# A change to a kernel

A Trainium2 kernel in raw Bass. Each change is traced through the code before it is run; then its result is given, and at the end why.

## The inputs

From the reference program:

~~~python
D_MODEL = 1024
BATCH = 1
SEQ = 256
DEPTH = 1
HEAD_DIM = 64
MOBA_HEADS = 8
MOBA_BLOCK = 256
MOBA_TOPK = 3
MOBA_Q_CHUNK = 16
SWA_Q_HEADS = 8
SWA_KV_HEADS = 2
SWA_WINDOW = 128
MEM_LEN = 256
XATTN_HEADS = 4
XATTN_HEAD_DIM = 128
N_GROUPS = 4
EXPERTS_PER_GROUP = 8
EXPERT_TOPK = 2
D_EXPERT = 256
RMS_EPS = 1e-6
NEG = -1e30
MOBA_WIDTH = MOBA_HEADS * HEAD_DIM
SWA_Q_WIDTH = SWA_Q_HEADS * HEAD_DIM
SWA_KV_WIDTH = SWA_KV_HEADS * HEAD_DIM
IN_SPLITS = (MOBA_WIDTH, MOBA_WIDTH, MOBA_WIDTH,
             SWA_Q_WIDTH, SWA_KV_WIDTH, SWA_KV_WIDTH,
             D_MODEL, D_MODEL)
IN_WIDTH = sum(IN_SPLITS)
kernel_name = "hybrid_moba_swa_gated_hiermoe"
_drawn_inputs = setup_inputs
def setup_inputs(seed: int = 0) -> dict:
    key = jax.random.key(seed)
    ks = jax.random.split(key, 24)
    L, D = DEPTH, D_MODEL
    f32 = jnp.float32
    nrm = lambda k, shape, fan_in: jax.random.normal(k, shape, f32) * (fan_in ** -0.5)
    gain = lambda k, shape: 1.0 + 0.02 * jax.random.normal(k, shape, f32)
    return {
        "x": jax.random.normal(ks[0], (BATCH, SEQ, D), f32),
        "mem": jax.random.normal(ks[1], (BATCH, MEM_LEN, D), f32),
        "mix_norm_g": gain(ks[2], (L, D)),
        "w_in": nrm(ks[3], (L, D, IN_WIDTH), D),
        "moba_out_w": nrm(ks[4], (L, MOBA_WIDTH, D), MOBA_WIDTH),
        "swa_out_w": nrm(ks[5], (L, SWA_Q_WIDTH, D), SWA_Q_WIDTH),
        "swa_sinks": 0.5 * jax.random.normal(ks[6], (L, SWA_Q_HEADS), f32),
        "mix_out_w": nrm(ks[7], (L, D, D), D),
        "xattn_norm_g": gain(ks[8], (L, D)),
        "mem_norm_g": gain(ks[9], (L, D)),
        "xattn_wq": nrm(ks[10], (L, D, XATTN_HEADS * XATTN_HEAD_DIM), D),
        "xattn_wkv": nrm(ks[11], (L, D, 2 * XATTN_HEADS * XATTN_HEAD_DIM), D),
        "xattn_wo": nrm(ks[12], (L, XATTN_HEADS * XATTN_HEAD_DIM, D), XATTN_HEADS * XATTN_HEAD_DIM),
        "ffn_norm_g": gain(ks[13], (L, D)),
        "router_group_w": nrm(ks[14], (L, D, N_GROUPS), D),
        "router_group_b": 0.01 * jax.random.normal(ks[15], (L, N_GROUPS), f32),
        "router_expert_w": nrm(ks[16], (L, D, N_GROUPS * EXPERTS_PER_GROUP), D),
        "router_expert_b": 0.01 * jax.random.normal(ks[17], (L, N_GROUPS * EXPERTS_PER_GROUP), f32),
        "expert_w_gate": nrm(ks[18], (L, N_GROUPS, EXPERTS_PER_GROUP, D, D_EXPERT), D),
        "expert_w_up": nrm(ks[19], (L, N_GROUPS, EXPERTS_PER_GROUP, D, D_EXPERT), D),
        "expert_w_down": nrm(ks[20], (L, N_GROUPS, EXPERTS_PER_GROUP, D_EXPERT, D), D_EXPERT),
        "final_norm_g": gain(ks[21], (D,)),
    }
def setup_inputs(seed=0):
    import zlib
    import numpy as np
    out = dict(_drawn_inputs(seed))
    spreads = {}
    factors = {'xattn_norm_g': 8.0,
     'mem_norm_g': 8.0,
     'router_group_b': 200.0,
     'router_expert_b': 42.488,
     'final_norm_g': 20.814,
     'ffn_norm_g': 8.0}
    for name, (base, spread) in spreads.items():
        noise = np.random.default_rng([zlib.crc32(name.encode()), seed]).standard_normal(out[name].shape)
        drawn = base * np.exp(spread * noise) if base else spread * noise
        out[name] = __import__('jax').numpy.asarray(drawn.astype(out[name].dtype))
    for name, factor in factors.items():
        out[name] = (out[name] * factor).astype(out[name].dtype)
    return out
~~~

## The kernel

This version passes the check below. Parts that the changes do not touch are left out, as marked.

~~~python
from contextlib import ExitStack
import concourse.bass as bass
from concourse import mybir
P = 128
def hybrid_layer(nc, x, mem, mix_norm_g, w_in, moba_out_w, swa_out_w, swa_sinks, mix_out_w, xattn_norm_g,
                 mem_norm_g, xattn_wq, xattn_wkv, xattn_wo, ffn_norm_g, router_group_w, router_group_b,
                 router_expert_w, router_expert_b, expert_w_gate, expert_w_up, expert_w_down,
                 final_norm_g, out):
    F32, F32R = mybir.dt.float32, mybir.dt.float32r
    I32, U32 = mybir.dt.int32, mybir.dt.uint32
    ALU, ACT, AX = mybir.AluOpType, mybir.ActivationFunctionType, mybir.AxisListType
    T, D = x.shape[1], x.shape[2]
    TT, KD = T // P, D // P
    HD, HEADS, WINDOW = 64, 8, 128
    PAIRS = HEADS // 2
    XH = 4
    XSCALE = float(P) ** -0.5
    NG, EPG = expert_w_gate.shape[1], expert_w_gate.shape[2]
    NE, FE = NG * EPG, expert_w_gate.shape[4]
    KF = FE // P
    WIN = 32
    QE = P // WIN
    QUADS = NE // QE
    ROUNDS = T // WIN
    EPS, NEG, BIG = 1e-6, -1e30, -3e38
    UNLISTED = 1000
    CW = 256
    HK = 4
    SK = T + WINDOW
# ... lines 30 to 36 left out
    def both_halves(w, col):
        return [w[:, h * HK:(h + 1) * HK, col:col + CW] for h in range(2)]
    halves, kinds = [], []
    for c in range(17):
        kinds.append(["qa", "qa", "ka", "ka", "va", "va", "qb", "qb", "kvb"][c] if c < 9 else "gate")
        halves += both_halves(win, c * CW)
    for m in range(4):
# ... lines 44 to 50 left out
        kinds.append("xo")
        halves += [wo[:, :, (2 * m + h) * CW:(2 * m + h + 1) * CW] for h in range(2)]
    NC, NH = len(kinds), len(halves)
    at = {k: kinds.index(k) for k in kinds}
    last = {k: NC - 1 - kinds[::-1].index(k) for k in kinds}
    ON_DVE = {"merge": 1, "mix": 1, "xo": 2}
    def evac_count(c):
        if kinds[c] in ON_DVE:
            return sum(ON_DVE.get(k, 0) for k in kinds[:c + 1])
        return sum(k not in ON_DVE for k in kinds[:c + 1])
    NW, NS = 3, 3
    GU_CHUNKS, MOE_CHUNKS = KD, KD + KF * 2
    BODY_QUADS = 4
    BODIES, BODY_CHUNKS = QUADS // BODY_QUADS, BODY_QUADS * MOE_CHUNKS
    SLOTS = 24
    def slot_of_chunk(i):
        return i % SLOTS
    def loads_of_slot(s):
        return sum(slot_of_chunk(i) == s for i in range(BODY_CHUNKS))
    def landed(i, body):
        s = slot_of_chunk(i)
        nth = sum(slot_of_chunk(n) == s for n in range(i))
        return body * (32 * loads_of_slot(s)) + 32 * (nth + 1)
    def previous_user(i):
        users = [n for n in range(BODY_CHUNKS) if slot_of_chunk(n) == slot_of_chunk(i)]
        return users[users.index(i) - 1] if users.index(i) else users[-1] - BODY_CHUNKS
    RUN = 4
    KH = KD // RUN
    wg_v = expert_w_gate[0].rearrange("g e (h p r) f -> h p (g e) (r f)", p=P, r=RUN)
    wu_v = expert_w_up[0].rearrange("g e (h p r) f -> h p (g e) (r f)", p=P, r=RUN)
    wd_v = expert_w_down[0].rearrange("g e (k p) d -> k p (g e) d", p=P)
    ctx = ExitStack()
    with ctx:
        place = [(nc.sbuf_base + 63) // 64 * 64]
        def region(nbytes):
            place[0] += nbytes
            assert place[0] <= nc.sbuf_usable_end
            return place[0] - nbytes
        def sb(name, shape, dt, offset=None):
            n = 4
            for s in shape[1:]:
                n *= s
            offset = region((n + 31) // 32 * 32) if offset is None else offset
            return nc.alloc_sbuf_tensor_at(name, shape, dt, offset=offset)
        slot_at = [region(8192) for _ in range(8)]
        mem_at = region(8192)
        mem_raw = sb("mem_raw", [P, TT, D], F32, mem_at)
# ... lines 98 to 100 left out
        r3 = region(16384)
        gates = sb("gates", [P, 2 * KD, T], F32, r3)
        wr = sb("wr", [P, KD, NG + NE], F32, r3)
        mix_at = region(16384)
        mixT_hi = sb("mixT_hi", [P, 2 * PAIRS, T], F32R, mix_at)
        mixT_lo = sb("mixT_lo", [P, 2 * PAIRS, T], F32R, mix_at + 8192)
        h2T_hi = sb("h2T_hi", [P, KD, T], F32R, mix_at)
        h2T_lo = sb("h2T_lo", [P, KD, T], F32R, mix_at + 8192)
        r2 = region(16384)
        qa = sb("qa", [P, PAIRS, T], F32, r2)
        ka = sb("ka", [P, PAIRS, T], F32, r2 + 4096)
        va = sb("va", [P, TT, HEADS * HD], F32, r2 + 8192)
        qb = sb("qb", [P, PAIRS, T], F32, r2 + 12288)
        memT_hi = sb("memT_hi", [P, KD, T], F32R, r2)
        memT_lo = sb("memT_lo", [P, KD, T], F32R, r2 + 8192)
        sc_at = region(8192)
        scores = sb("scores", [P, 2, 2, SK], F32, sc_at)
        g_rows = sb("g_rows", [4 * KD, P], F32, sc_at)
        xprob = sb("xprob", [P, XH, TT, T], F32, sc_at)
        w_at = region(NW * HK * CW * 4)
        w_raw = sb("w_raw", [P, NW, HK, CW], F32, w_at)
        spare_at = region(4096)
        ring_at = [region(8192) for _ in range(NS)]
        w_hi = [sb(f"w_hi{b}", [P, HK, CW], F32R, a) for b, a in enumerate(ring_at)]
        w_lo = [sb(f"w_lo{b}", [P, HK, CW], F32R, a + 4096) for b, a in enumerate(ring_at)]
        r1 = region(16384)
        hT_hi = sb("hT_hi", [P, KD, T], F32R, r1)
        hT_lo = sb("hT_lo", [P, KD, T], F32R, r1 + 8192)
        mgT_hi = sb("mgT_hi", [P, KD, T], F32R, r1)
        mgT_lo = sb("mgT_lo", [P, KD, T], F32R, r1 + 8192)
        oxT_hi = sb("oxT_hi", [P, XH, T], F32R, r1)
        oxT_lo = sb("oxT_lo", [P, XH, T], F32R, r1 + 8192)
        xpT = sb("xpT", [P, 2, 2 * T], F32, r1 + 4096)
        h3T = [sb(f"h3T{u}", [P, 2, T], F32, r1 + (4096, 6144, 12288, 14336)[u]) for u in range(4)]
        xres_at = region(8192)
        xres = sb("xres", [P, TT, D], F32, xres_at)
        slot_at += [mem_at, r3, r3 + 8192, mix_at, mix_at + 8192, r2, r2 + 8192, sc_at, w_at, w_at + 8192, *ring_at,
                    r1, r1 + 8192, xres_at]
        slots = [sb(f"moe_slot{s}", [P, 2048], F32, a) for s, a in enumerate(slot_at)]
        assert len(slots) == SLOTS and spare_at == w_at + 12288
        xn_at = region(8192)
        xn = sb("xn", [P, TT, D], F32, xn_at)
        qx = sb("qx", [P, XH, T], F32, xn_at)
        kx = sb("kx", [P, XH, T], F32, xn_at + 4096)
        xg = sb("xg", [P, TT, D], F32, xn_at)
        own = region(6272)
        moe_x = sb("moe_x", [P, 4, P], F32, own)
        y0_sb = sb("y0_sb", [P, 512], F32, own)
        y1_sb = sb("y1_sb", [P, 512], F32, own + 2048)
        hid = sb("hid", [P, FE], F32, own + 2048)
        hidT = sb("hidT", [P, KF, P], F32, own + 2048)
        selwT = sb("selwT", [P, T], F32, own + 4096)
        sel = sb("sel", [P, TT, QE, WIN], F32, own + 5120)
        dist = sb("dist", [P, 2, SK], F32, own)
        vx = sb("vx", [P, TT, XH * P], F32, own)
        ones = sb("ones", [P, P], F32, own + 3072)
        below = sb("below", [P, P], F32, own + 3584)
        ones_r = sb("ones_r", [P, P], F32R, own + 4096)
        below_r = sb("below_r", [P, P], F32R, own + 4608)
        wrg = sb("wrg", [P, KD, NG + NE], F32, own + 5120)
        fin_rows = sb("fin_rows", [P, TT, D], F32, slot_at[0])
        fin_half = sb("fin_half", [P, TT, 512], F32, slot_at[1])
        fin_g = sb("fin_g", [P, D], F32, slot_at[2])
        def packed(at, end):
            def tile(name, shape, dt=F32):
                nonlocal at
                n = 4
                for s in shape[1:]:
                    n *= s
                at += (n + 31) // 32 * 32
                assert at <= end
                return nc.alloc_sbuf_tensor_at(name, shape, dt, offset=at - (n + 31) // 32 * 32)
            return tile
        small = packed(own, own + 2048)
        logit = small("logit", [P, TT, NE])
# ... lines 176 to 191 left out
        gains_moe = sb("gains_moe", [P, KH, RUN], F32)
# ... lines 193 to 209 left out
        PJ, SC, PT, PO = ([ctx.enter_context(nc.psum_tensor(f"{n}{i}", [P, 512], F32)) for i in range(2)]
                          for n in ("proj", "score", "probt", "attno"))
        LOGIT, LISTED, COUNTS = SC[0], SC[1], PT[0]
        ACC = ((PO[0], PJ[1]), (PO[1], PT[1]))
        HID_T, SEL_T = PT[0][:, 0:KF * P], SC[1][:, 0:T]
        NT_BANKS = (PT[0], PT[1], SC[0], SC[1])
        NT_BANKS3 = (SC[0], SC[1], PT[1], PO[1])
        def sem(name):
            return ctx.enter_context(nc.semaphore(name))
        x_in = [sem(f"x_in{t}") for t in range(TT)]
        mem_in, gain_in, small_in, wr_in, fin_in, gm_in = (
            sem(n) for n in ("mem_in", "gain_in", "small_in", "wr_in", "fin_in", "gm_in"))
        w_in_sem = [sem(f"w_loaded{i}") for i in range(NW)]
        moe_in = [sem(f"moe_loaded{i}") for i in range(SLOTS)]
# ... lines 224 to 242 left out
        r_step, r_top, r_exp, r_mask, pos_ps, trips_set = (
            sem(n) for n in ("r_step", "r_top", "r_exp", "r_mask", "pos_ps", "trips_set"))
        sel_made, gather_ps, moe_x_sb, selT_ps, selT_sb, chunk_used, silu_done, hid_done = (
            sem(n) for n in ("sel_made", "gather_ps", "moe_x_sb", "selT_ps", "selT_sb", "chunk_used",
                             "silu_done", "hid_done"))
        hidT_ps, hidT_sb, y_act, y_dve, y0_ps = (
# ... lines 249 to 256 left out
        def sq_count(n, t):
            return 2 * n + t + 1 if n in (0, MEM_NORM) else 4 + 4 * (n - X2_NORM) + 3 + t
        STEPS = HEADS + 3
        FIRST_UNDER = 6
        XS_BANKS = (SC[0], SC[1], PO[0], PO[1])
        UNITS = 2 * PAIRS
        def s_max_count(j):
            return 2 * min(j + 1, PAIRS) + 4 * max(j + 1 - PAIRS, 0)
        def s_exp_count(j):
            return 4 * min(j + 1, PAIRS) + 5 * max(j + 1 - PAIRS, 0)
        @block.sync
        def _(sp):
            for t in range(TT):
                sp.dma_start(xres[:, t], x[0, t * P:(t + 1) * P, :]).then_inc(x_in[t], 16)
            for i, g in enumerate((mix_norm_g, mem_norm_g, xattn_norm_g, ffn_norm_g)):
                sp.dma_start(g_rows[i * KD:(i + 1) * KD, :], g[0].rearrange("(k p) -> k p", p=P)).then_inc(gain_in, 16)
            def load_half(g):
                if g >= NW:
                    sp.wait_ge(lo_done, g - NW + 1)
                sp.dma_start(w_raw[:, g % NW], halves[g]).then_inc(w_in_sem[g % NW], 16)
            def load_experts(i, body):
                q, c = divmod(i, MOE_CHUNKS)
                s, e0 = slot_of_chunk(i), (body * BODY_QUADS + q) * QE
                if c < GU_CHUNKS:
                    kh, e = divmod(c, QE)
                    dst = slots[s][:].rearrange("p (j n) -> p j n", j=2)
                    sp.dma_start(dst[:, 0:1], wg_v[kh, :, bass.ds(e0 + e, 1), :]).then_inc(moe_in[s], 16)
                    sp.dma_start(dst[:, 1:2], wu_v[kh, :, bass.ds(e0 + e, 1), :]).then_inc(moe_in[s], 16)
                else:
                    kt, pair = divmod(c - GU_CHUNKS, 2)
                    dst = slots[s][:].rearrange("p (e d) -> p e d", e=2)
                    for i in range(2):
                        sp.dma_start(dst[:, i:i + 1], wd_v[kt, :, bass.ds(e0 + 2 * pair + i, 1), :])\
                            .then_inc(moe_in[s], 16)
            for g in range(NW):
                load_half(g)
            sp.dma_start(gains_moe[:], ffn_norm_g[0].rearrange("(h p r) -> p h r", p=P, r=RUN)).then_inc(gm_in, 16)
            sp.dma_start(mem_raw[:], mem[0].rearrange("(t p) d -> p t d", p=P)).then_inc(mem_in, 16)
            sp.dma_start(wr[:, :, 0:NG], router_group_w[0].rearrange("(k p) n -> p k n", p=P)).then_inc(wr_in, 16)
            sp.dma_start(wr[:, :, NG:NG + NE], router_expert_w[0].rearrange("(k p) n -> p k n", p=P))\
                .then_inc(wr_in, 16)
            prefetched = 0
            for g in range(NW, NH):
                load_half(g)
                if g >= 12 and g % 3 == 0 and prefetched < 8:
                    load_experts(prefetched, 0)
                    prefetched += 1
                if g == 2 * at["merge"] + 2:
                    sp.wait_ge(pv_ps, UNITS)
                    load_experts(8, 0)
                if g in (2 * at["kx"] + 4, 2 * at["kx"] + 6):
                    sp.wait_ge(mg_lo, 4)
                    load_experts(9 + (g - 2 * at["kx"] - 4) // 2, 0)
                if g in (2 * V1 + 3, 2 * V1 + 4):
                    sp.wait_ge(half_done, 2 * last["qx"] + 2)
                    load_experts(11 + g - 2 * V1 - 3, 0)
            assert prefetched == 8
            sp.wait_ge(half_done, 2 * V1 + 2)
            load_experts(13, 0)
# ... lines 316 to 330 left out
            for i in range(SLOTS, BODY_CHUNKS):
                sp.wait_ge(chunk_used, previous_user(i) + 1)
                load_experts(i, 0)
            sp.wait_ge(trips_set, 1)
            total = sp.value_load(trips[0:1, 0:1], min_val=BODIES, max_val=BODIES * ROUNDS)
            with sp.Fori(1, total) as body:
                for i in range(BODY_CHUNKS):
                    sp.wait_ge(chunk_used, body * BODY_CHUNKS + previous_user(i) + 1)
                    load_experts(i, body % BODIES)
            sp.wait_ge(sel_made, total * (2 * BODY_QUADS))
# ... lines 341 to 381 left out
            def inverse_root(n):
                for t in range(TT):
                    pool.wait_ge(ms_done, 2 * n + t + 1)
                    pool.tensor_tensor(rnorm[:, n, t:t + 1], mean_eps[:, n, t:t + 1], mhalf[:, 0:1], ALU.pow)\
                        .then_inc(rs_done, 1)
# ... lines 387 to 408 left out
            def then(op):
                nonlocal written
                op.then_inc(w_step, 1)
                written += 1
                pool.wait_ge(w_step, written)
# ... lines 414 to 423 left out
        def _(act):
# ... lines 425 to 429 left out
            act.dma_start(br[:, NG:NG + NE], router_expert_b).then_inc(small_in, 16)
            def squares(n, src, t, half, junk=xn):
                cols = slice(half * 512, (half + 1) * 512)
                act.activation(junk[:, t, cols], src, ACT.Square, scale=float(D) ** -0.5,
                               accum_out=mean_sq[:, n, t, half:half + 1]).then_inc(sq_done, 1)
            def whole_squares(n, rows, t):
                act.activation(xn[:, t], rows[:, t], ACT.Square, scale=float(D) ** -0.5,
                               accum_out=mean_sq[:, n, t, 0:1]).then_inc(sq_done, 1)
            def row_squares(n, rows, t, half):
                act.activation(PO[0][:], rows[:, t, half * 512:(half + 1) * 512], ACT.Square, scale=float(D) ** -0.5,
                               accum_out=mean_sq[:, n, t, half:half + 1]).then_inc(sq_done, 1)
                act.wait_ge(sq_done, 5 + 4 * (n - X2_NORM) + 2 * half + t)
            def unit_hi(n, hi, u):
                act.wait_ge(nt_ps, 4 * n + u + 1)
                for i in range(2):
                    k = 2 * u + i
                    op = act.activation(hi[:, k], NT_BANKS[u][:, i * T:(i + 1) * T], ACT.Copy,
                                        scale=gains[:, n, k:k + 1])
                op.then_inc(nt_hi, 1)
            def split_hi(g):
                if g >= NH:
                    return
                act.wait_ge(w_in_sem[g % NW], 16 * (g // NW + 1))
                if g >= NS:
                    act.wait_ge(half_done, g - NS + 1)
                act.activation(w_hi[g % NS][:], w_raw[:, g % NW], ACT.Copy).then_inc(hi_done, 1)
# ... lines 456 to 483 left out
            def exponentials(j):
                b = j % 2
                act.wait_ge(s_max, s_max_count(j))
                for tt in range(TT):
                    cols = slice(0, P) if tt == 0 else slice(P, SK)
                    for hh in range(2):
                        i = 2 * tt + hh
                        act.activation(scores[:, b, hh, cols], scores[:, b, hh, cols], ACT.Exp,
                                       bias=nmax[:, b, tt, hh:hh + 1], accum_out=rsum[:, b, i:i + 1]).then_inc(s_exp, 1)
                if j >= PAIRS:
                    act.activation(sink_exp[:, b], sink_arg[:, b], ACT.Exp).then_inc(s_exp, 1)
            def prob_out(j):
                act.wait_ge(pt_ps, j + 1)
                if j:
                    act.wait_ge(pv_ps, j)
                for hh in range(2):
                    act.activation(probT[:, hh], PT[hh][:, 0:SK], ACT.Copy).then_inc(pt_sb, 1)
            def mix_out_hi(j):
                act.wait_ge(pv_ps, j + 1)
                act.activation(mixT_hi[:, j], PO[j % 2][:, 0:T], ACT.Copy).then_inc(mix_hi, 1)
# ... lines 504 to 506 left out
            act.wait_ge(rs_done, 1)
            act.activation(xn[:, 0], xres[:, 0], ACT.Copy, scale=rnorm[:, 0, 0:1]).then_inc(x0n_done, 1)
            split_hi(0)
            act.wait_ge(c_gain, 1)
# ... lines 511 to 534 left out
            def sigmoids(m):
                for g in (0, KD):
                    act.activation(gates[:, g + 2 * m:g + 2 * m + 2], gates[:, g + 2 * m:g + 2 * m + 2],
                                   ACT.Sigmoid).then_inc(sig_done, 1)
# ... lines 539 to 543 left out
            def merged_hi(m):
                act.wait_ge(mg_sum, m + 1)
                act.activation(mgT_hi[:, 2 * m:2 * m + 2], gates[:, 2 * m:2 * m + 2], ACT.Copy).then_inc(mg_hi, 1)
# ... lines 547 to 554 left out
            def step(c):
                split_hi(2 * c + 2)
                split_hi(2 * c + 3)
                if kinds[c] not in ON_DVE:
                    evacuate(c)
# ... lines 560 to 578 left out
            def xexponentials(h):
                act.wait_ge(xs_max, 2 * h + 2)
                for tt in range(TT):
                    act.activation(xprob[:, h, tt], XS_BANKS[h][:, tt * T:(tt + 1) * T], ACT.Exp,
                                   scale=xscale[:, tt:tt + 1], bias=xnmax[:, h, tt:tt + 1],
                                   accum_out=xsum[:, h, tt:tt + 1]).then_inc(xs_exp, 1)
# ... lines 585 to 591 left out
            def ox_out_hi(h):
                act.wait_ge(xpv_ps, h + 1)
                act.activation(oxT_hi[:, h], PO[h % 2][:, 0:T], ACT.Copy).then_inc(ox_hi, 1)
# ... lines 595 to 605 left out
            def h3_out(u):
                act.wait_ge(nt_ps, 4 * X3_NORM + u + 1)
                act.activation(h3T[u][:], NT_BANKS3[u][:].rearrange("p (k q) -> p k q", k=2),
                               ACT.Copy).then_inc(h3_act, 1)
            h3_out(0)
            act.wait_ge(ev_dve, evac_count(NC - 1) - 2)
            for t in range(TT):
                row_squares(X3_NORM, xres, t, 0)
            h3_out(2)
            act.wait_ge(ev_dve, evac_count(NC - 1))
            for t in range(TT):
                row_squares(X3_NORM, xres, t, 1)
            for t in range(TT):
                act.wait_ge(rs_done, 2 * X3_NORM + t + 1)
                for h in range(2):
                    half = slice(h * (D // 2), (h + 1) * (D // 2))
                    if KH == 2:
                        src = xres[:, t, half].rearrange("p (q r) -> p r q", r=RUN)
                        dst = xg[:, t, half].rearrange("p (r q) -> p r q", r=RUN)
                    else:
                        runs = slice(h * (RUN // 2), (h + 1) * (RUN // 2))
                        src = xres[:, t].rearrange("p (q r) -> p r q", r=RUN)[:, runs]
                        dst = xg[:, t].rearrange("p (r q) -> p r q", r=RUN)[:, runs]
                    act.activation(dst, src, ACT.Copy, scale=rnorm[:, X3_NORM, t:t + 1]).then_inc(xg_done, 1)
            act.wait_ge(r_top, 2)
            for t in range(TT):
                act.activation(g_exp[:, t], g_log[:, t, 0:NG], ACT.Exp, bias=g_neg[:, t:t + 1],
                               accum_out=g_sum[:, t:t + 1]).then_inc(r_exp, 1)
            for t in range(TT):
                act.activation(e2[:, t:t + 1], e_top[:, t, 1:2], ACT.Exp, bias=e_neg[:, t:t + 1]).then_inc(r_exp, 1)
            act.wait_ge(trips_set, 1)
            total = act.value_load(trips[0:1, 0:1], min_val=BODIES, max_val=BODIES * ROUNDS)
            with act.Fori(0, total) as body:
                for q in range(BODY_QUADS):
                    n = body * BODY_QUADS + q
                    act.wait_ge(chunk_used, n * MOE_CHUNKS + GU_CHUNKS)
                    act.activation(hid[:], PJ[0][:, 0:FE], ACT.Silu).then_inc(silu_done, 1)
                    act.wait_ge(hidT_ps, n + 1)
                    act.activation(hidT[:], HID_T.rearrange("p (k s) -> p k s", k=KF), ACT.Copy)\
# ... lines 645 to 657 left out
        def _(dve):
            def means(n, t):
                dve.wait_ge(sq_done, sq_count(n, t))
                dve.tensor_scalar(mean_eps[:, n, t:t + 1], mean_sq[:, n, t, 0:1], mean_sq[:, n, t, 1:2], EPS,
                                  ALU.add, ALU.add).then_inc(ms_done, 1)
            def normalise(n, src, tiles=range(TT)):
                for t in range(TT):
                    means(n, t)
                for t in tiles:
                    dve.wait_ge(rs_done, 2 * n + t + 1)
                    dve.tensor_scalar(xn[:, t], src[:, t], rnorm[:, n, t:t + 1], None, ALU.mult).then_inc(xn_done, 1)
            def unit_lo(n, hi, lo, u):
                dve.wait_ge(nt_hi, 4 * n + u + 1)
                for i in range(2):
                    k = 2 * u + i
                    op = dve.scalar_tensor_tensor(out=lo[:, k], in0=NT_BANKS[u][:, i * T:(i + 1) * T],
                                                  scalar=gains[:, n, k:k + 1], in1=hi[:, k].bitcast(F32),
                                                  op0=ALU.mult, op1=ALU.subtract)
                op.then_inc(nt_lo, 1)
            def split_lo(g):
                if g >= NH:
                    return
                dve.wait_ge(hi_done, g + 1)
                dve.tensor_tensor(w_lo[g % NS][:], w_raw[:, g % NW], w_hi[g % NS][:].bitcast(F32), ALU.subtract)\
                    .then_inc(lo_done, 1)
            def bias_and_max(j):
# ... lines 684 to 696 left out
                if swa:
                    h = 2 * (j % PAIRS)
                    count = s_max_count(j)
                    dve.wait_ge(s_max, count - 2)
                    dve.tensor_tensor(nmax[:, b], nmax[:, b], nsinks[:, h:h + 2].unsqueeze(1).broadcast_to([P, 2, 2]),
                                      ALU.min).then_inc(s_max, 1)
                    dve.wait_ge(s_max, count - 1)
                    dve.tensor_tensor(sink_arg[:, b].rearrange("p (t h) -> p t h", t=2), nmax[:, b],
                                      sinks[:, h:h + 2].unsqueeze(1).broadcast_to([P, 2, 2]), ALU.add)\
                        .then_inc(s_max, 1)
            sunk = [0]
            def inverse_sums(j):
                b = j % 2
                dve.wait_ge(s_exp, s_exp_count(j))
                if j >= PAIRS:
                    dve.tensor_tensor(rsum[:, b], rsum[:, b], sink_exp[:, b], ALU.add).then_inc(c_sink, 1)
                    sunk[0] += 1
                    dve.wait_ge(c_sink, 1 + sunk[0])
                dve.reciprocal(rinv[:, b], rsum[:, b]).then_inc(s_inv, 1)
            def mix_out_lo(j):
                dve.wait_ge(mix_hi, j + 1)
                dve.tensor_tensor(mixT_lo[:, j], PO[j % 2][:, 0:T], mixT_hi[:, j].bitcast(F32), ALU.subtract)\
                    .then_inc(mix_lo, 1)
            normalise(0, xres, [1])
            dve.wait_ge(c_gain_ps, 1)
            dve.tensor_copy(gains[:], PO[0][:, 0:4 * KD].rearrange("p (n k) -> p n k", n=4)).then_inc(c_gain, 1)
            split_lo(0)
            dve.wait_ge(c_gain, 1)
# ... lines 725 to 753 left out
            def merged_lo(m):
                dve.wait_ge(mg_hi, m + 1)
                dve.tensor_tensor(mgT_lo[:, 2 * m:2 * m + 2], gates[:, 2 * m:2 * m + 2],
                                  mgT_hi[:, 2 * m:2 * m + 2].bitcast(F32), ALU.subtract).then_inc(mg_lo, 1)
            for m in range(4):
# ... lines 759 to 773 left out
                dve.tensor_tensor(ga, ga, gb, ALU.add).then_inc(mg_sum, 1)
            def add_residual(src, col):
                dst = xres[:, :, col:col + CW]
                dve.tensor_tensor(dst, dst, src[:].rearrange("p (t n) -> p t n", t=TT), ALU.add).then_inc(ev_dve, 1)
            def step(c):
                split_lo(2 * c + 2)
                split_lo(2 * c + 3)
# ... lines 781 to 799 left out
            def x_maxima(h):
                dve.wait_ge(xs_ps, h + 1)
                dve.tensor_reduce(xmax[:, h], XS_BANKS[h][:].rearrange("p (t m) -> p t m", t=TT), axis=AX.X,
                                  op=ALU.max).then_inc(xs_max, 1)
                dve.wait_ge(xs_max, 2 * h + 1)
                dve.scalar_tensor_tensor(out=xnmax[:, h], in0=xmax[:, h], scalar=-1.0, in1=xscale[:], op0=ALU.mult,
                                         op1=ALU.mult).then_inc(xs_max, 1)
            def x_inverse_sums(h):
                dve.wait_ge(xs_exp, 2 * h + 2)
                dve.reciprocal(xinv[:, h], xsum[:, h]).then_inc(xs_inv, 1)
# ... lines 810 to 819 left out
            def ox_out_lo(h):
                dve.wait_ge(ox_hi, h + 1)
                dve.tensor_tensor(oxT_lo[:, h], PO[h % 2][:, 0:T], oxT_hi[:, h].bitcast(F32), ALU.subtract)\
                    .then_inc(ox_lo, 1)
# ... lines 824 to 835 left out
            def h3_out(u):
                dve.wait_ge(nt_ps, 4 * X3_NORM + u + 1)
                dve.tensor_copy(h3T[u][:], NT_BANKS3[u][:].rearrange("p (k q) -> p k q", k=2))\
                    .then_inc(h3_dve, 1)
# ... lines 840 to 849 left out
            def mark(ts, op):
                op.then_inc(r_step, 1)
                steps[0] += 1
                for t in ts:
                    done[t] = steps[0]
            def after(ts):
                dve.wait_ge(r_step, max(done[t] for t in ts))
# ... lines 857 to 908 left out
            def one_hots(experts):
                dve.tensor_tensor(sel[:], posm[:, :, experts].unsqueeze(3).broadcast_to([P, TT, QE, WIN]),
                                  iota_s, ALU.is_equal).then_inc(sel_made, 1)
# ... lines 912 to 928 left out
            dve.wait_ge(c_gain, 3)
            dve.wait_ge(gm_in, 16)
            dve.wait_ge(r_ew, 1)
            dve.wait_ge(trips_set, 1)
            total = dve.value_load(trips[0:1, 0:1], min_val=BODIES, max_val=BODIES * ROUNDS)
            with dve.Fori(0, total) as body:
                for q in range(BODY_QUADS):
# ... lines 936 to 944 left out
                    dve.tensor_tensor(sel[:], sel[:], wboth[:, :, experts].unsqueeze(3)
                                      .broadcast_to([P, TT, QE, WIN]), ALU.mult).then_inc(sel_made, 1)
                    dve.tensor_scalar(posm[:, :, experts], posm[:, :, experts], -float(WIN), None, ALU.add)\
                        .then_inc(slots_moved, 1)
                    dve.wait_ge(slots_moved, n + 1)
                    dve.wait_ge(silu_done, n + 1)
                    dve.tensor_tensor(hid[:], hid[:], PJ[0][:, FE:2 * FE], ALU.mult).then_inc(hid_done, 1)
                    dve.wait_ge(selT_ps, n + 1)
                    dve.tensor_copy(selwT[:], SEL_T).then_inc(selT_sb, 1)
                    next_body = (body + (q + 1) // BODY_QUADS) % BODIES
                    one_hots(bass.ds(next_body * (BODY_QUADS * QE) + (q + 1) % BODY_QUADS * QE, QE))
                    dve.wait_ge(chunk_used, n * MOE_CHUNKS + MOE_CHUNKS)
                    dve.tensor_copy(y1_sb[:], SC[1][:]).then_inc(y_dve, 1)
            dve.wait_ge(fin_in, 16)
# ... lines 959 to 969 left out
        def _(pe):
            def transpose_unit(banks, src, u, t):
                for i in range(2):
                    k = 2 * u + i
                    op = pe.transpose(banks[u][:, i * T + t * P:i * T + (t + 1) * P], src[:, t, k * P:(k + 1) * P],
                                      ident[:])
                return op
            def transpose_normalised(ready):
                for units in ((0, 1), (2, 3)):
                    for t in range(TT):
                        pe.wait_ge(*ready[t])
                        for u in units:
                            op = transpose_unit(NT_BANKS, xn, u, t)
                            if t == TT - 1:
                                op.then_inc(nt_ps, 1)
            def transpose_residual(banks, u, added_count):
                pe.wait_ge(ev_dve, added_count)
                for t in range(TT):
                    op = transpose_unit(banks, xres, u, t)
                op.then_inc(nt_ps, 1)
            def product(ps, a, b, start, stop):
                pe.matmul(ps, a[0], b[0], start=start, stop=False, skip_group_check=True)
                pe.matmul(ps, a[0], b[1], start=False, stop=False, skip_group_check=True)
                return pe.matmul(ps, a[1], b[0], start=False, stop=stop, skip_group_check=True)
            def half_chunk(g, hi, lo, ready=None, before=0, tiles=1):
# ... lines 995 to 998 left out
                if h == 0 and c >= 2:
                    pe.wait_ge(ev_dve if kinds[c - 2] in ON_DVE else ev_act, evac_count(c - 2))
                if g == 2 * at["merge"] + 1:
                    pe.wait_ge(nt_lo, 4 * MEM_NORM + 2)
# ... lines 1003 to 1005 left out
                for k in range(HK):
                    if ready is not None and k % tiles == 0:
                        pe.wait_ge(ready, before + (k0 + k) // tiles + 1)
                    for j in range(2):
                        W = (w_hi[b][:, k], w_lo[b][:, k])
                        wcol = [w[:, j * P:(j + 1) * P] for w in W]
                        X = (hi[:, k0 + k], lo[:, k0 + k])
# ... lines 1013 to 1023 left out
            def pair_scores(j):
                swa, i = divmod(j, PAIRS)
                pe.wait_ge(ev_act, evac_count(at["kvb"] if swa else at["ka"] + i // 2))
                if j:
                    pe.wait_ge(s_bias, 2 * j)
# ... lines 1029 to 1038 left out
            def pair_transposes(j):
                pe.wait_ge(s_norm, 4 * (j + 1))
                if j:
                    pe.wait_ge(pt_sb, 2 * j)
                for hh in range(2):
                    for i in range(3):
                        cols = slice(i * P, (i + 1) * P)
                        op = pe.transpose(PT[hh][:, cols], scores[:, j % 2, hh, cols], ident[:])
                op.then_inc(pt_ps, 1)
            def pair_values(j):
                swa, i = divmod(j, PAIRS)
                pe.wait_ge(ev_act, evac_count(at["kvb"] if swa else at["va"] + i // 2))
                pe.wait_ge(pt_sb, 2 * j + 2)
                if j >= 2:
# ... lines 1053 to 1061 left out
            pe.wait_ge(gain_in, 64)
            pe.transpose(PO[0][:, 0:4 * KD], g_rows[:], ident[0:4 * KD, 0:4 * KD]).then_inc(c_gain_ps, 1)
            transpose_normalised(((x0n_done, 1), (xn_done, 1)))
            pe.wait_ge(c_ones, 1)
# ... lines 1066 to 1087 left out
            def chunk(c, hi, lo, *ready):
                half_chunk(2 * c, hi, lo, *ready)
                half_chunk(2 * c + 1, hi, lo, *ready)
# ... lines 1091 to 1103 left out
            def x_scores(h):
                pe.wait_ge(ev_act, evac_count((at["qx"], last["qx"])[h // 2]))
                for tt in range(TT):
                    op = pe.matmul(XS_BANKS[h][:, tt * T:(tt + 1) * T], qx[:, h, tt * P:(tt + 1) * P], kx[:, h],
                                   start=True, stop=True)
                op.then_inc(xs_ps, 1)
# ... lines 1110 to 1115 left out
            def x_transposes(h):
                pe.wait_ge(xs_norm, 2 * h + 2)
                for mt in range(2):
                    for tt in range(TT):
                        op = pe.transpose(PT[h % 2][:, mt * T + tt * P:mt * T + (tt + 1) * P],
                                          xprob[:, h, tt, mt * P:(mt + 1) * P], ident[:])
                op.then_inc(xpt_ps, 1)
            def x_values(h):
                pe.wait_ge((xpt_act, xpt_dve)[h % 2], h // 2 + 1)
                if h >= 2:
                    pe.wait_ge(ox_lo, h - 1)
                for mt in range(2):
                    op = pe.matmul(PO[h % 2][:, 0:T], vx[:, mt, h * P:(h + 1) * P], xpT[:, h % 2, mt * T:(mt + 1) * T],
                                   start=mt == 0, stop=mt == 1)
                op.then_inc(xpv_ps, 1)
# ... lines 1131 to 1137 left out
            X = 2 * at["xo"]
# ... lines 1139 to 1145 left out
            def logits(ks):
                for k in ks:
                    for t in range(TT):
                        op = pe.matmul(LOGIT[:, t * 64:t * 64 + NG + NE], h3T[k // 2][:, k % 2, t * P:(t + 1) * P], wrg[:, k],
                                       start=k == 0 and t == 0, stop=k == KD - 1, skip_group_check=True)
                return op
# ... lines 1152 to 1160 left out
            def copy_residual(half):
                for t in range(TT):
                    op = pe.matmul(ACC[t][half][:], ident[:], xres[:, t, half * 512:(half + 1) * 512], start=True,
                                   stop=True)
                return op
            pe.wait_ge(sq_done, sq_count(X3_NORM, TT - 1))
            copy_residual(0)
# ... lines 1168 to 1175 left out
            def copy_residual_tile(t, half):
                return pe.matmul(ACC[t][half][:], ident[:], xres[:, t, half * 512:(half + 1) * 512], start=True,
                                 stop=True)
            copy_residual_tile(0, 1)
            def gather(half):
                for k in range(half * 4, half * 4 + 4):
                    for t in range(TT):
                        op = pe.matmul(SC[half][:, (k % 4) * P:(k % 4 + 1) * P], xg[:, t, k * P:(k + 1) * P],
                                       sel[:, t].rearrange("p e s -> p (e s)"), start=t == 0, stop=t == TT - 1)
                op.then_inc(gather_ps, 1)
            pe.wait_ge(xg_done, 2 * TT)
            pe.wait_ge(sel_made, 1)
            gather(0)
            copy_residual_tile(1, 1).then_inc(res_copied, 1)
            pe.wait_ge(trips_set, 1)
            total = pe.value_load(trips[0:1, 0:1], min_val=BODIES, max_val=BODIES * ROUNDS)
            with pe.Fori(0, total) as body:
                for q in range(BODY_QUADS):
                    n = body * BODY_QUADS + q
                    for k in range(KD):
                        kh, r = divmod(k, RUN)
                        if r == 0:
                            if kh == 1:
                                gather(1)
                            pe.wait_ge(moe_x_sb, n * 2 + kh + 1)
                            for e in range(QE):
                                i = q * MOE_CHUNKS + kh * QE + e
                                pe.wait_ge(moe_in[slot_of_chunk(i)], landed(i, body))
                        for e in range(QE):
                            s = slot_of_chunk(q * MOE_CHUNKS + kh * QE + e)
                            both_w = slots[s][:].rearrange("p (j r f) -> p r j f", j=2, r=RUN)
                            op = pe.matmul(PJ[0][e * WIN:(e + 1) * WIN, :].rearrange("p (j f) -> p j f", j=2),
                                           moe_x[:, k % 4, e * WIN:(e + 1) * WIN], both_w[:, r],
                                           start=k == 0, stop=k == KD - 1)
                            if r == RUN - 1:
                                op.then_inc(chunk_used, 1)
                    pe.wait_ge(sel_made, n * 2 + 2)
                    for t in range(TT):
                        op = pe.transpose(SEL_T[:, t * P:(t + 1) * P], sel[:, t].rearrange("p e s -> p (e s)"),
                                          ident[:])
                    op.then_inc(selT_ps, 1)
                    pe.wait_ge(hid_done, n + 1)
                    for k in range(KF):
                        op = pe.transpose(HID_T[:, k * P:(k + 1) * P], hid[:, k * P:(k + 1) * P], ident[:])
                    op.then_inc(hidT_ps, 1)
                    def down_loaded(kt):
                        for pair in range(2):
                            i = q * MOE_CHUNKS + GU_CHUNKS + 2 * kt + pair
                            pe.wait_ge(moe_in[slot_of_chunk(i)], landed(i, body))
                    def down(half, kt):
                        for e in range(QE):
                            s = slot_of_chunk(q * MOE_CHUNKS + GU_CHUNKS + 2 * kt + e // 2)
                            col = (e % 2) * D + half * 512
                            op = pe.matmul(SC[half][e * WIN:(e + 1) * WIN, :], hidT[:, kt, e * WIN:(e + 1) * WIN],
                                           slots[s][:, col:col + 512], start=kt == 0, stop=kt == KF - 1)
                            if half == 1 and e % 2 == 1:
                                op.then_inc(chunk_used, 1)
                        return op
                    def back_to_tokens(t, half):
                        pe.matmul(ACC[t][half][:], selwT[:, t * P:(t + 1) * P],
                                  (y0_sb, y1_sb)[half][:], start=False, stop=True,
                                  skip_group_check=True).then_inc(back_ps[t][half], 1)
# ... lines 1238 to 1253 left out
_INS = ["x", "mem", "mix_norm_g", "w_in", "moba_out_w", "swa_out_w", "swa_sinks", "mix_out_w", "xattn_norm_g",
        "mem_norm_g", "xattn_wq", "xattn_wkv", "xattn_wo", "ffn_norm_g", "router_group_w", "router_group_b",
        "router_expert_w", "router_expert_b", "expert_w_gate", "expert_w_up", "expert_w_down", "final_norm_g"]
_OUTS = [((1, 256, 1024), "float32")]
def kernel(**inputs):
# ... lines 1259 to 1264 left out
    for name in _INS:
        a = _np.ascontiguousarray(inputs[name])
        arrays[f"in_{name}_dram"] = a
        args.append(nc.dram_tensor(f"in_{name}_dram", a.shape, _mybir.dt.from_np(a.dtype), kind="ExternalInput").ap())
    for i, (shape, dtype) in enumerate(_OUTS):
        dt = _mybir.dt.from_np(_np.dtype(dtype))
        args.append(nc.dram_tensor(f"out_{i}_dram", shape, dt, kind="ExternalOutput").ap())
# ... lines 1272 to 1276 left out
~~~

## The check

Each version is built for the chip and then run in the instruction-level simulator with its race detector on. The run must end, and the outputs must be finite and agree with the reference within bounds. A version can fail by a data race, a semaphore race, a deadlock, NaN or inf, wrong values, a read of memory that it has not written, or a refusal by the build. The simulator fills memory that was never written with NaN and refuses most reads of bytes that still belong to an earlier tile. The race detector takes semaphore waits and drains, with what follows from them, as order. Queue order serves between TensorE's matmuls and transposes, except in the row-tile case below; on another engine it does not order a compute instruction's write after an earlier compute instruction's read, whatever the distance. It also counts as data races, when nothing orders them, two engines on one PSUM bank and 32-partition quadrant, reads included; two matmuls from different row tiles of one tiling mode into one bank and quadrant; and two Pool instructions in which different Q7 cores both read or both write the same 16 partitions, the cores being counted from each operand's start partition. A wait on an engine's compute instruction covers its earlier compute instructions. Most reads of SBUF or PSUM bytes last written under another tensor's name are refused, padding included.

## Change 1, to the kernel above

~~~diff
--- before.py
+++ after.py
@@ -63,21 +63,24 @@
     BODY_QUADS = 4
     BODIES, BODY_CHUNKS = QUADS // BODY_QUADS, BODY_QUADS * MOE_CHUNKS
     SLOTS = 24
+    WIDE = (1, 2)
     def slot_of_chunk(i):
         return i % SLOTS
-    def loads_of_slot(s):
-        return sum(slot_of_chunk(i) == s for i in range(BODY_CHUNKS))
+    def wide(i):
+        return i // MOE_CHUNKS in WIDE and i % MOE_CHUNKS < GU_CHUNKS
+    def steps_of_chunk(i):
+        return 16 if wide(i) else 32
     def landed(i, body):
-        s = slot_of_chunk(i)
-        nth = sum(slot_of_chunk(n) == s for n in range(i))
-        return body * (32 * loads_of_slot(s)) + 32 * (nth + 1)
+        users = [n for n in range(BODY_CHUNKS) if slot_of_chunk(n) == slot_of_chunk(i)]
+        return body * sum(steps_of_chunk(n) for n in users) + sum(steps_of_chunk(n) for n in users if n <= i)
     def previous_user(i):
         users = [n for n in range(BODY_CHUNKS) if slot_of_chunk(n) == slot_of_chunk(i)]
         return users[users.index(i) - 1] if users.index(i) else users[-1] - BODY_CHUNKS
     RUN = 4
     KH = KD // RUN
-    wg_v = expert_w_gate[0].rearrange("g e (h p r) f -> h p (g e) (r f)", p=P, r=RUN)
-    wu_v = expert_w_up[0].rearrange("g e (h p r) f -> h p (g e) (r f)", p=P, r=RUN)
+    wg_v = expert_w_gate[0].rearrange("g e (p h r) f -> h p (g e) (r f)", p=P, r=RUN)
+    wu_v = expert_w_up[0].rearrange("g e (p h r) f -> h p (g e) (r f)", p=P, r=RUN)
+    wide_v = [w[0].rearrange("g e (p k) f -> p (g e) (k f)", p=P) for w in (expert_w_gate, expert_w_up)]
     wd_v = expert_w_down[0].rearrange("g e (k p) d -> k p (g e) d", p=P)
     ctx = ExitStack()
     with ctx:
@@ -136,8 +139,10 @@
         xres = sb("xres", [P, TT, D], F32, xres_at)
         slot_at += [mem_at, r3, r3 + 8192, mix_at, mix_at + 8192, r2, r2 + 8192, sc_at, w_at, w_at + 8192, *ring_at,
                     r1, r1 + 8192, xres_at]
-        slots = [sb(f"moe_slot{s}", [P, 2048], F32, a) for s, a in enumerate(slot_at)]
-        assert len(slots) == SLOTS and spare_at == w_at + 12288
+        assert len(slot_at) == SLOTS and spare_at == w_at + 12288
+        assert all(slot_at[s + 1] == slot_at[s] + 8192 for s in range(SLOTS - 1))
+        slot_pairs = [sb(f"moe_pair{s}", [P, 4096], F32, slot_at[2 * s]) for s in range(SLOTS // 2)]
+        slots = [slot_pairs[s // 2][:, s % 2 * 2048:(s % 2 + 1) * 2048] for s in range(SLOTS)]
         xn_at = region(8192)
         xn = sb("xn", [P, TT, D], F32, xn_at)
         qx = sb("qx", [P, XH, T], F32, xn_at)
@@ -277,7 +282,10 @@
             def load_experts(i, body):
                 q, c = divmod(i, MOE_CHUNKS)
                 s, e0 = slot_of_chunk(i), (body * BODY_QUADS + q) * QE
-                if c < GU_CHUNKS:
+                if wide(i):
+                    e, j = divmod(c, 2)
+                    sp.dma_start(slots[s][:].unsqueeze(1), wide_v[j][:, bass.ds(e0 + e, 1), :]).then_inc(moe_in[s], 16)
+                elif c < GU_CHUNKS:
                     kh, e = divmod(c, QE)
                     dst = slots[s][:].rearrange("p (j n) -> p j n", j=2)
                     sp.dma_start(dst[:, 0:1], wg_v[kh, :, bass.ds(e0 + e, 1), :]).then_inc(moe_in[s], 16)
@@ -290,7 +298,7 @@
                             .then_inc(moe_in[s], 16)
             for g in range(NW):
                 load_half(g)
-            sp.dma_start(gains_moe[:], ffn_norm_g[0].rearrange("(h p r) -> p h r", p=P, r=RUN)).then_inc(gm_in, 16)
+            sp.dma_start(gains_moe[:], ffn_norm_g[0].rearrange("(p h r) -> p h r", p=P, r=RUN)).then_inc(gm_in, 16)
             sp.dma_start(mem_raw[:], mem[0].rearrange("(t p) d -> p t d", p=P)).then_inc(mem_in, 16)
             sp.dma_start(wr[:, :, 0:NG], router_group_w[0].rearrange("(k p) n -> p k n", p=P)).then_inc(wr_in, 16)
             sp.dma_start(wr[:, :, NG:NG + NE], router_expert_w[0].rearrange("(k p) n -> p k n", p=P))\
@@ -618,14 +626,9 @@
             for t in range(TT):
                 act.wait_ge(rs_done, 2 * X3_NORM + t + 1)
                 for h in range(2):
-                    half = slice(h * (D // 2), (h + 1) * (D // 2))
-                    if KH == 2:
-                        src = xres[:, t, half].rearrange("p (q r) -> p r q", r=RUN)
-                        dst = xg[:, t, half].rearrange("p (r q) -> p r q", r=RUN)
-                    else:
-                        runs = slice(h * (RUN // 2), (h + 1) * (RUN // 2))
-                        src = xres[:, t].rearrange("p (q r) -> p r q", r=RUN)[:, runs]
-                        dst = xg[:, t].rearrange("p (r q) -> p r q", r=RUN)[:, runs]
+                    runs = slice(h * RUN, (h + 1) * RUN)
+                    src = xres[:, t].rearrange("p (q r) -> p r q", r=KD)[:, runs]
+                    dst = xg[:, t].rearrange("p (r q) -> p r q", r=KD)[:, runs]
                     act.activation(dst, src, ACT.Copy, scale=rnorm[:, X3_NORM, t:t + 1]).then_inc(xg_done, 1)
             act.wait_ge(r_top, 2)
             for t in range(TT):
@@ -1198,16 +1201,25 @@
                             if kh == 1:
                                 gather(1)
                             pe.wait_ge(moe_x_sb, n * 2 + kh + 1)
-                            for e in range(QE):
-                                i = q * MOE_CHUNKS + kh * QE + e
+                            if q not in WIDE:
+                                first, count = q * MOE_CHUNKS + kh * QE, QE
+                            else:
+                                first, count = q * MOE_CHUNKS, (0 if kh else GU_CHUNKS)
+                            for i in range(first, first + count):
                                 pe.wait_ge(moe_in[slot_of_chunk(i)], landed(i, body))
                         for e in range(QE):
-                            s = slot_of_chunk(q * MOE_CHUNKS + kh * QE + e)
-                            both_w = slots[s][:].rearrange("p (j r f) -> p r j f", j=2, r=RUN)
+                            if q in WIDE:
+                                pair = slot_pairs[slot_of_chunk(q * MOE_CHUNKS + 2 * e) // 2]
+                                both_w = pair[:].rearrange("p (j k f) -> p k j f", j=2, k=KD)[:, k]
+                            else:
+                                s = slot_of_chunk(q * MOE_CHUNKS + kh * QE + e)
+                                both_w = slots[s][:].rearrange("p (j r f) -> p r j f", j=2, r=RUN)[:, r]
                             op = pe.matmul(PJ[0][e * WIN:(e + 1) * WIN, :].rearrange("p (j f) -> p j f", j=2),
-                                           moe_x[:, k % 4, e * WIN:(e + 1) * WIN], both_w[:, r],
+                                           moe_x[:, k % 4, e * WIN:(e + 1) * WIN], both_w,
                                            start=k == 0, stop=k == KD - 1)
-                            if r == RUN - 1:
+                            if q in WIDE and k == KD - 1:
+                                op.then_inc(chunk_used, 2)
+                            elif q not in WIDE and r == RUN - 1:
                                 op.then_inc(chunk_used, 1)
                     pe.wait_ge(sel_made, n * 2 + 2)
                     for t in range(TT):
~~~

### Trace

1. Hunks in order.
 - Helpers: `WIDE = (1, 2)`, `wide`, `steps_of_chunk`, a rewritten `landed`, and `loads_of_slot` removed. The `moe_in` counts are touched.
 - Views: `wg_v` and `wu_v` go from `(h p r)` to `(p h r)`, and `wide_v` is new.
 - SBUF: twelve `moe_pair` tensors of [128, 4096] replace 24 `moe_slot` tensors. `slots[s]` becomes a slice, and a contiguity assert is added.
 - SP `load_experts`: a wide chunk is one DMA of one matrix.
 - SP: the `gains_moe` source changes order.
 - ACT: the `xres` to `xg` permutation uses `r=KD`.
 - PE: the `moe_in` waits, the moving operand, and `chunk_used` incremented by 2 in wide quads.

2. Numbers. KD = 8, KF = 2, GU_CHUNKS = 8, MOE_CHUNKS = 8 + 4 = 12. NE = 32, QE = 4, QUADS = 8, BODIES = 2, BODY_CHUNKS = 48. With 24 slots, quads 0 and 2 use slots 0..11, and quads 1 and 3 use 12..23. Wide chunks are 12..19 (slots 12..19) and 24..31 (slots 0..7).

3. Does the new contiguity assert hold? Slots 0..7 are eight regions of 8192, then comes `mem_at`. `r3 = region(16384)` follows, with lines 98 to 100 left out between them. The rest adds up: `mix_at` = r3 + 16384, `r2` = mix_at + 16384, `sc_at` = r2 + 16384, `w_at` = sc_at + 8192. NW*HK*CW*4 = 12288, and spare 4096 gives w_at + 16384 = `ring_at[0]`. Three rings of 8192 follow, then r1 of 16384, then `xres_at`. The one link not printed is mem_at to r3. The line before the gap is `mem_raw = sb(..., mem_at)`, which takes no region; an `sb` call without an offset inside the gap would make the assert fail. That remains a small open point. No SBUF total grows.

4. Do names cause a refused read? A wide read of `moe_pair6` covers slots 12 and 13, that is `mix_at + 8192` and `r2`. Both halves are written by DMAs through slices of the same pair tensor. Chunk 12 fills floats 0..2047 and chunk 13 fills 2048..4095. Every narrow chunk also fills its full 2048 floats, as 1024 + 1024. All reads go through `slots` or `slot_pairs`, so the name last written is the name read.

5. Source layout. In `wide_v`, row = p*8 + k, and a (k f) run is 8*256 = 2048 contiguous floats. The destination `slots[s][:].unsqueeze(1)` is [128, 1, 2048] and the source `[:, bass.ds(e0 + e, 1), :]` is [128, 1, 2048], so the shapes agree. `divmod(c, 2)` gives c = 0: expert 0 gate; c = 1: expert 0 up; c = 7: expert 3 up. The partition stays in dim 0, and the non-leading dims step inside a partition.

6. PE operand. For q = 1, e = 2: `slot_of_chunk(12 + 4) // 2` = 8, so pair 8 = slots 16 and 17, loaded by c = 4 and 5 (expert 2, gate and up). `"p (j k f) -> p k j f"` with j = 2, k = 8 gives j stride 2048 and k stride 256. Row k is taken as [128, 2, 256], 512 columns, one bank. For q = 2, e = 3: slot (24 + 6) % 24 = 6, pair 3, slots 6 and 7. All first slots are even. The output AP and its column tile are unchanged.

7. Do the contraction rows match? Narrow: row = p*8 + kh*4 + r, and k = kh*4 + r, so row = p*8 + k. The token side: `xres[:, t].rearrange("p (q r) -> p r q", r=8)` puts source column q*8 + r at `xg` column r*128 + q. `gather` takes `xg[:, t, k*P:(k+1)*P]`, so partition q of `moe_x` slice k holds feature q*8 + k. The gain in `(p h r)` order is g[p*8 + h*4 + r]. All three agree for both quad kinds. The scaling line that uses `gains_moe` is left out, but its index [p, h, r] keeps the meaning of (kh, r). The router uses `h3T` and `wrg`, not this order.

8. Does the changed `xg` read outrun a writer? The h = 0 op now reads columns over all 1024 rather than 0..511. ACT already waits on `ev_dve, evac_count(NC - 1)` before any of these ops, so both halves of `xres` are final. The written `xg` columns are still h*512..h*512+511. `pe.wait_ge(xg_done, 2 * TT)` waits for all four ops, hence no half-ready read. The guard before slot 23 is loaded over `xres` lies in lines 316 to 330, left out; since t = 1, h = 1 read `xres` before too, only a wait on less than all four ops could matter.

9. `landed` by hand. Slot 0 users are 0 (32) and 24 (16): landed(0, b) = 48b + 32, landed(24, b) = 48b + 48. Slot 12 users are 12 (16) and 36 (32): 48b + 16, then 48b + 48. Slot 8: 64b + 32, 64b + 64. These match one `then_inc(…, 16)` for wide and two for narrow. Can a later DMA's partial counts satisfy a wait? The load of chunk 36 starts only after `chunk_used` from the wide matmuls, which follow PE's wait for chunk 12. Where a narrow chunk has two DMAs on one semaphore, the wait asks for the full sum of both. No ambiguous wait results.

10. `chunk_used`. Narrow quad: 4 after kh = 0, 4 after kh = 1, 4 for down. Wide quad: 2, 4, 6, 8 at k = 7, then 4 for down. Both total 12, so `n * MOE_CHUNKS + GU_CHUNKS` and `+ MOE_CHUNKS` stay exact. Freeing: chunk 36 waits for 13; after q = 1, e = 0 the count is 12 + 2 = 14 and slots 12 and 13 are both finished. Chunk 38 waits for 15 and gets 16. Next body chunk 0 waits for 48 - 24 + 1 = 25 and gets 26 at q = 2, e = 0. An odd threshold is passed only when its pair is done.

11. Is the later release a cycle? q = 2 needs chunks 24..31, which wait for counts 1..8, all from q = 0. Its down chunks 32..35 wait for 9..12. q = 3 needs 36..47, waiting for 13..24, all reached in q = 1. The next body's q = 0 needs chunks 0..11, waiting for up to 36, reached by the end of q = 2. SP issues in chunk order and every wait points at an earlier quad, so there is no cycle on SP and PE.

12. Hidden listener: does anything wait on `chunk_used` at n*12 + 4 to reuse `moe_x` between kh = 0 and kh = 1? In a wide quad that count would come only after PE waits on `moe_x_sb, n * 2 + 2`, a deadlock. The `moe_x` writer is left out. What is printed is `gather(1)` issued after all kh = 0 matmuls, with `gather_ps` on its last matmul. The writer must wait for it to read SC[1], and it covers the kh = 0 reads of `moe_x`. Nothing printed requires the middle count.

13. Increment by 2 on a matmul. The Trainium skill, in its main guide, says compute semaphores increment by 1. The passing code shows only increments of 1 on engine instructions. Whether the builder refuses 2 is not printed. `then_inc` takes the amount as an argument, so this is a residual risk rather than a finding.

14. Tail. `fin_rows`, `fin_half` and `fin_g` reuse slots 0..2, last read by q = 2 gate/up. SP's `wait_ge(sel_made, total * 8)` is met by the weighting in the last quad (1 + 2n + 1 with n = 4*total - 1). DVE reaches that only after `chunk_used` covered all of q = 2. The later wide release is therefore covered. `loads_of_slot` has no printed use left.

15. Weighing. Layout, counts, release order and names all close on printed lines. The riskiest new access is the load of chunk 36 over slot 12 after a pair release, closed by `op.then_inc(chunk_used, 2)` at k = 7. Residual doubts are the increment of 2, a hidden middle-count wait and the unseen gap before `r3`. The forecast is a pass.

Verdict before the run: it passes the check (chance of passing: 82 in 100).

### Result

The version passed the check. It also gave the right result on a Trainium2 chip.

## Why change 1 passed

A near version read memory that it had not written, or went out of bounds:

~~~text
RuntimeError: Attempt to read data for sbuf tensor moe_pair6_117 (id: 74) accessed memory that's potentially conflicting with
  - moe_slot12_99 (line 97, 
~~~

From that version to this one:

~~~diff
--- before.py
+++ after.py
@@ -140,8 +140,8 @@
         slot_at += [mem_at, r3, r3 + 8192, mix_at, mix_at + 8192, r2, r2 + 8192, sc_at, w_at, w_at + 8192, *ring_at,
                     r1, r1 + 8192, xres_at]
-        slots = [sb(f"moe_slot{s}", [P, 2048], F32, a) for s, a in enumerate(slot_at)]
-        assert len(slots) == SLOTS and spare_at == w_at + 12288
+        assert len(slot_at) == SLOTS and spare_at == w_at + 12288
         assert all(slot_at[s + 1] == slot_at[s] + 8192 for s in range(SLOTS - 1))
-        slot_pairs = [sb(f"moe_pair{s}", [P, 2, KD, FE], F32, slot_at[2 * s]) for s in range(SLOTS // 2)]
+        slot_pairs = [sb(f"moe_pair{s}", [P, 4096], F32, slot_at[2 * s]) for s in range(SLOTS // 2)]
+        slots = [slot_pairs[s // 2][:, s % 2 * 2048:(s % 2 + 1) * 2048] for s in range(SLOTS)]
         xn_at = region(8192)
         xn = sb("xn", [P, TT, D], F32, xn_at)
@@ -1210,5 +1210,6 @@
                         for e in range(QE):
                             if q in WIDE:
-                                both_w = slot_pairs[slot_of_chunk(q * MOE_CHUNKS + 2 * e) // 2][:, :, k]
+                                pair = slot_pairs[slot_of_chunk(q * MOE_CHUNKS + 2 * e) // 2]
+                                both_w = pair[:].rearrange("p (j k f) -> p k j f", j=2, k=KD)[:, k]
                             else:
                                 s = slot_of_chunk(q * MOE_CHUNKS + kh * QE + e)
~~~

The change could most easily have broken at the name under which a wide quad reads its weights. PE now reads across two slots: for q = 1, e = 0, `slot_of_chunk(12) // 2` is 6, so `moe_pair6` is read over the bytes of slots 12 and 13. The DMAs for chunks 12 and 13 fill those halves. What keeps this right is `slots = [slot_pairs[s // 2][:, s % 2 * 2048:(s % 2 + 1) * 2048] ...]`: every load, narrow or wide, writes a slice of the pair tensor that PE later reads.

In the near version `slots` still created separate `moe_slot{s}` tensors at the same addresses. The DMA wrote `moe_slot12` and PE read `moe_pair6`, which is the pair of names in the message. The deciding rule is the checker's: most reads of bytes last written under another tensor's name are refused.

Flattening the pair to [P, 4096] serves the slices. The rearrange to `"p (j k f) -> p k j f"` then yields the same [128, 2, 256] operand as `[:, :, k]`.

The rest also holds. Rows are p*8 + k on both operands, and `chunk_used` still totals 12 per quad. By the addresses, the near version would read the same bytes on a chip; not run.

The trace in hindsight. Step 4 decided it: it traced `moe_pair6` over slots 12 and 13 and found every write to be a slice of that same tensor. Steps 7, 9 and 10 close the row order, the `moe_in` sums (48b + 16 and 48b + 48 for slot 12) and the release counts (14 against a threshold of 13).

The pass settles the doubts left open: the gap before `r3` in step 3, the `xres` reload guard in step 8, the unseen `moe_x` writer in step 12, and whether `then_inc(chunk_used, 2)` is accepted in step 13. Steps 3, 8 and 12 rested partly on left-out lines. For step 13 the Trainium skill's main guide gives compute increments as 1, yet the increment of 2 passed both the simulator and the chip.

To carry over. When a change reads several adjacent buffers as one wider tensor, check that the last write of those bytes before the read goes through a slice of that same tensor, since most reads of bytes last written under another name are refused by this checker.
